# A change to a kernel

A Trainium2 kernel in Tile for eight cores. Each change is traced through the code before it is run; then its result is given, and at the end why.

## The inputs

From the reference program:

~~~python
D_MODEL = 1024
BATCH = 1
SEQ = 1024
DEPTH = 1
CHUNK = 64
RNN_WIDTH = 1024
RNN_HEADS = 8
RNN_HEAD_DIM = RNN_WIDTH // RNN_HEADS
CONV_WIDTH = 4
LRU_C = 8.0
SGU_WIDTH = 1024
SGU_GROUPS = 8
SGU_GROUP_DIM = SGU_WIDTH // SGU_GROUPS
SGU_BLOCK = 2 * CHUNK
D_FF = 3 * D_MODEL
FFN_CONV_WIDTH = 3
N_BRANCHES = 2
N_MOD = 6
EPS = 1e-6
IN_COLS = 2 * RNN_WIDTH + 2 * SGU_WIDTH + N_BRANCHES * D_MODEL
kernel_name = "hybrid_rglru_sgu_convffn_block"
_drawn_inputs = setup_float32
def setup_float32(seed: int = 0) -> dict:
    key = jax.random.key(0)
    ks = jax.random.split(key, 26)
    def nrm(k, shape, scale):
        return jax.random.normal(k, shape, jnp.float32) * scale
    a_c = jax.random.uniform(ks[12], (DEPTH, RNN_WIDTH), jnp.float32, 0.9, 0.999)
    s = a_c ** (1.0 / LRU_C)
    lru_lambda = jnp.log(s) - jnp.log1p(-s)
    return {
        "x": nrm(ks[0], (BATCH, SEQ, D_MODEL), 1.0),
        "c": nrm(ks[1], (BATCH, D_MODEL), 1.0),
        "w_ada": nrm(ks[2], (DEPTH, D_MODEL, N_MOD * D_MODEL), D_MODEL ** -0.5),
        "b_ada": nrm(ks[3], (DEPTH, N_MOD * D_MODEL), 0.02),
        "norm_mix_g": 1.0 + nrm(ks[4], (DEPTH, D_MODEL), 0.05),
        "w_in": nrm(ks[5], (DEPTH, D_MODEL, IN_COLS), D_MODEL ** -0.5),
        "rnn_conv_w": nrm(ks[6], (DEPTH, CONV_WIDTH, RNN_WIDTH), CONV_WIDTH ** -0.5),
        "rnn_conv_b": nrm(ks[7], (DEPTH, RNN_WIDTH), 0.02),
        "lru_w_a": nrm(ks[8], (DEPTH, RNN_HEADS, RNN_HEAD_DIM, RNN_HEAD_DIM), RNN_HEAD_DIM ** -0.5),
        "lru_b_a": nrm(ks[9], (DEPTH, RNN_WIDTH), 0.02),
        "lru_w_x": nrm(ks[10], (DEPTH, RNN_HEADS, RNN_HEAD_DIM, RNN_HEAD_DIM), RNN_HEAD_DIM ** -0.5),
        "lru_b_x": nrm(ks[11], (DEPTH, RNN_WIDTH), 0.02),
        "lru_lambda": lru_lambda,
        "sgu_ln_g": 1.0 + nrm(ks[13], (DEPTH, SGU_WIDTH), 0.05),
        "sgu_ln_b": nrm(ks[14], (DEPTH, SGU_WIDTH), 0.02),
        "sgu_w_s": nrm(ks[15], (DEPTH, SGU_GROUPS, SGU_BLOCK, SGU_BLOCK), SGU_BLOCK ** -0.5),
        "sgu_b_s": 1.0 + nrm(ks[16], (DEPTH, SGU_GROUPS, SGU_BLOCK), 0.1),
        "w_branch_a": nrm(ks[17], (DEPTH, RNN_WIDTH, D_MODEL), RNN_WIDTH ** -0.5),
        "w_branch_b": nrm(ks[18], (DEPTH, SGU_WIDTH, D_MODEL), SGU_WIDTH ** -0.5),
        "w_out": nrm(ks[19], (DEPTH, D_MODEL, D_MODEL), D_MODEL ** -0.5),
        "norm_ffn_g": 1.0 + nrm(ks[20], (DEPTH, D_MODEL), 0.05),
        "w_up": nrm(ks[21], (DEPTH, D_MODEL, 2 * D_FF), D_MODEL ** -0.5),
        "ffn_conv_w": nrm(ks[22], (DEPTH, FFN_CONV_WIDTH, 2 * D_FF), FFN_CONV_WIDTH ** -0.5),
        "ffn_conv_b": nrm(ks[23], (DEPTH, 2 * D_FF), 0.02),
        "w_down": nrm(ks[24], (DEPTH, D_FF, D_MODEL), D_FF ** -0.5),
        "norm_final_g": 1.0 + nrm(ks[25], (D_MODEL,), 0.05),
    }
def setup_float32(seed=0):
    import zlib
    import numpy as np
    out = dict(_drawn_inputs(seed))
    spreads = {}
    factors = {'lru_b_a': 38.301,
     'lru_b_x': 8.0,
     'sgu_ln_g': 6.996,
     'sgu_ln_b': 28.588,
     'ffn_conv_b': 6.072,
     'rnn_conv_b': 3.577,
     'sgu_b_s': 3.564,
     'norm_ffn_g': 2.725}
    for name, (base, spread) in spreads.items():
        noise = np.random.default_rng([zlib.crc32(name.encode()), seed]).standard_normal(out[name].shape)
        drawn = base * np.exp(spread * noise) if base else spread * noise
        out[name] = __import__('jax').numpy.asarray(drawn.astype(out[name].dtype))
    for name, factor in factors.items():
        out[name] = (out[name] * factor).astype(out[name].dtype)
    return out
def setup_inputs():
    return {k: jnp.asarray(v).astype(jnp.bfloat16) for k, v in setup_float32(0).items()}
~~~

## The kernel

This version passes the check below.

~~~python
from concourse import mybir, bass, masks
from concourse.libnrt import PhysicalAddress, get_dma_mask_from_physical, logical_to_physical_core_id
BF = mybir.dt.bfloat16
F32 = mybir.dt.float32
AF = mybir.ActivationFunctionType
OP = mybir.AluOpType
SH = ("core_a", "core_b", "hbm")
EPS = 1e-6
def input_shard_spec():
    return {
        "rnn_conv_w": (None, None, SH),
        "rnn_conv_b": (None, SH),
        "lru_w_a": (None, SH, None, None),
        "lru_b_a": (None, SH),
        "lru_w_x": (None, SH, None, None),
        "lru_b_x": (None, SH),
        "lru_lambda": (None, SH),
        "sgu_ln_g": (None, SH),
        "sgu_ln_b": (None, SH),
        "sgu_w_s": (None, SH, None, None),
        "sgu_b_s": (None, SH, None),
    }
def kernel(tc, ins, outs):
    nc = tc.nc
    V, S, G, T = nc.vector, nc.scalar, nc.gpsimd, nc.tensor
    out = outs[0]
    def bc(ap, shape):
        return ap.to_broadcast(shape)
    def dep(later, earlier, reason):
        tc.add_manual_dep(
            later.ins, earlier.ins.name,
            mybir.DependencyInfo(mybir.DependencyClass.Sync, mybir.DependencyReason.DATA), reason=reason)
    with tc.sbuf_pool(name="sb", bufs=1) as pool, tc.psum_pool(name="ps", bufs=1) as pp, \
            tc.manual_schedule():
        def tl(shape, dt=BF, name=None, tag=None, bufs=None):
            kw = {}
            if tag is not None:
                kw["tag"] = tag
            if bufs is not None:
                kw["bufs"] = bufs
            return pool.tile(shape, dt, name=name, **kw)
        cnt = [0]
        def ps(tag="mm", shape=(128, 512), bufs=None, dt=F32):
            bufs = {"mm": 5, "bb": 2, "sm": 1}[tag]
            cnt[0] += 1
            return pp.tile(list(shape), dt, name=f"p{cnt[0]}_{tag}", tag=tag, bufs=bufs)
        e0r = tl([128, 8, 2], F32, "e0r")
        e1r = tl([128, 8, 4], F32, "e1r")
        str_ = [tl([128, 8, 24], F32, f"str{w}") for w in range(2)]
        yar = [tl([128, 8, 64], BF, f"yar{w}") for w in range(2)]
        ubr = [tl([128, 8, 64], BF, f"ubr{w}") for w in range(2)]
        tgr = [tl([128, 8, 2, 64], BF, f"tgr{w}") for w in range(2)]
        H2 = [tl([128, 8, 8, 64], BF, f"H2{w}") for w in range(2)]
        acr = [[tl([128, 8, 64], BF, f"acr{w}{j}") for j in range(3)] for w in range(2)]
        shared = [e0r, e1r, *str_, *yar, *ubr, *tgr, *H2, *acr[0], *acr[1]]
        with tc.collective(replica_groups=[list(range(8))], shared_outs=[s[:] for s in shared], sems=26) as cc:
            si = [0]
            def xch(dst, src, a2a):
                sem = cc.sems[si[0]]
                si[0] += 1
                if a2a:
                    pat = dict(rearrange="R p S f -> S p R f")
                else:
                    pat = dict(repeat="R p f -> S p R f")
                inc = cc.remote_dma_broadcast_einops(dst, src, remote_sem=sem, **pat)
                cc.wait_inc(sem, inc, acquire=[dst])
                return cc.last_trigger
            inflight = []
            def load(dst, src, nbytes, lim=1100000):
                d_ = nc.sync.dma_start(out=dst, in_=src)
                tot = nbytes
                for e, nb in reversed(inflight):
                    tot += nb
                    if tot > lim:
                        dep(d_, e, "bounded load depth")
                        break
                inflight.append((d_, nbytes))
                return d_
            X = ins["x"][0]
            wada = ins["w_ada"][0].rearrange("(k p) c -> p k c", p=128)
            bada = ins["b_ada"][0].rearrange("(a p) -> a p", p=128)
            win = ins["w_in"][0].rearrange("(k p) c -> p k c", p=128)
            rowsL = tl([9, 128], BF, "rowsL")
            rowsE = tl([10, 128], BF, "rowsE")
            rowsA = tl([7, 128], BF, "rowsA")
            rowsB = tl([2, 128], BF, "rowsB")
            rowsC = tl([20, 128], BF, "rowsC")
            fcr = tl([4, 2, 384], BF, "fcr")
            lwa = tl([128, 128], BF, "lwa")
            lwx = tl([128, 128], BF, "lwx")
            ws = tl([128, 128], BF, "ws")
            bsr = tl([1, 128], BF, "bsr")
            fcw = ins["ffn_conv_w"][0].rearrange("t (s c) -> t s c", s=2)
            fcb = ins["ffn_conv_b"][:, :].rearrange("t (s c) -> t s c", s=2)
            xo = tl([128, 1024], BF, "xo")
            xo_src = X.rearrange("(w t) d -> w t d", w=2)
            S.dma_start(out=rowsL[0:8, :], in_=ins["c"][0].rearrange("(a p) -> a p", p=128))
            S.dma_start(out=rowsL[8:9, :], in_=ins["lru_lambda"][:, :])
            S.dma_start(out=rowsE[0:8, :], in_=ins["norm_mix_g"][0].rearrange("(a p) -> a p", p=128))
            S.dma_start(out=rowsA[0:4, :], in_=ins["rnn_conv_w"][0])
            pid = nc.sync.partition_id()
            for w in range(2):
                load(xo[w * 64:(w + 1) * 64, :], xo_src[w, bass.ds(pid * 64, 64), :], 131072)
            ada1 = tl([128, 8, 256], BF, "ada1", tag="ada", bufs=2)
            for hh in range(2):
                load(ada1[:, 4 * hh:4 * hh + 4, :], wada[:, 4 * hh:4 * hh + 4, bass.ds(pid * 256, 256)], 262144,
                     lim=2000000)
            nc.sync.dma_start(out=rowsE[8:10, :], in_=bada[bass.ds(pid * 2, 2), :])
            w_sec = {}
            winT = tl([128, 6144], BF, "winT", tag="win")
            def load_sec(nm, base, width):
                o = {"xr": 0, "zv": 1024, "gr": 2048, "zu": 3072, "g": 4096}[nm]
                w_sec[nm] = winT[:, o:o + 8 * width].rearrange("p (k c) -> p k c", k=8)
                return [load(w_sec[nm][:, 4 * h:4 * h + 4, :], win[:, 4 * h:4 * h + 4, bass.ds(pid * width + base, width)],
                             256000) for h in range(2)]
            load_sec("xr", 0, 128)
            first_w = load_sec("zv", 3072, 128)[1]
            nc.sync.dma_start(out=lwa[:], in_=ins["lru_w_a"][0, 0])
            nc.sync.dma_start(out=lwx[:], in_=ins["lru_w_x"][0, 0])
            nc.sync.dma_start(out=ws[:], in_=ins["sgu_w_s"][0, 0])
            load_sec("gr", 1024, 128)
            load_sec("g", 4096, 256)
            second_w = load_sec("zu", 2048, 128)[0]
            nc.sync.dma_start(out=rowsC[0:8, :], in_=ins["norm_ffn_g"][0].rearrange("(a p) -> a p", p=128))
            nc.sync.dma_start(out=rowsC[8:16, :], in_=ins["norm_final_g"][:].rearrange("(a p) -> a p", p=128))
            nc.sync.dma_start(out=rowsC[16:20, :], in_=bada[bass.ds(pid * 4 + 16, 4), :])
            nc.sync.dma_start(out=fcr[0:3], in_=fcw[:, :, bass.ds(pid * 384, 384)])
            nc.sync.dma_start(out=fcr[3:4], in_=fcb[:, :, bass.ds(pid * 384, 384)])
            def load_big(src, nm, tag):
                wt = tl([128, 8, 1024], BF, nm, tag=tag)
                s = src.rearrange("(k p) c -> p k c", p=128)
                for i in range(8):
                    load(wt[:, i, :], s[:, i, :], 262144)
                return wt
            ada2 = []
            for hh in range(2):
                a2 = tl([128, 8, 256], BF, f"ada2{hh}", tag="ada", bufs=2)
                for h in range(2):
                    load(a2[:, 4 * h:4 * h + 4, :],
                         wada[:, 4 * h:4 * h + 4, bass.ds(pid * 512 + 2048 + hh * 256, 256)], 262144)
                ada2.append(a2)
            wB = load_big(ins["w_branch_b"][0], "wB", "wb")
            wA = load_big(ins["w_branch_a"][0], "wA", "wa")
            wO = load_big(ins["w_out"][0], "wO", "wo")
            wup = ins["w_up"][0].rearrange("(k p) (s c) -> p k s c", p=128, s=2)
            wu = tl([128, 8, 2, 384], BF, "wu")
            for kk in range(4):
                for s_ in range(2):
                    load(wu[:, 2 * kk:2 * kk + 2, s_, :], wup[:, 2 * kk:2 * kk + 2, s_, bass.ds(pid * 384, 384)],
                         200000)
            ones = tl([128, 512], BF, "ones")
            V.memset(ones[:], 1.0)
            identf = tl([128, 128], F32, "identf")
            masks.make_identity(nc, identf[:])
            ident = tl([128, 128], BF, "ident")
            V.tensor_copy(ident[:], identf[:])
            tril = tl([128, 128], BF, "tril")
            masks.make_lower_triangular(nc, tril[:])
            mhalf = tl([128, 4], F32, "mhalf")
            V.memset(mhalf[:], -0.5)
            epst = tl([128, 1], F32, "epst")
            V.memset(epst[:], EPS)
            dmy = tl([128, 2], F32, "dmy")
            V.memset(dmy[:], 0.5)
            for i, nm in enumerate(["rnn_conv_b", "lru_b_a", "lru_b_x"]):
                G.dma_start(out=rowsA[4 + i:5 + i, :], in_=ins[nm][:, :])
            for i, nm in enumerate(["sgu_ln_g", "sgu_ln_b"]):
                G.dma_start(out=rowsB[i:1 + i, :], in_=ins[nm][:, :])
            G.dma_start(out=bsr[:], in_=ins["sgu_b_s"][0])
            def warm(n):
                p = ps("mm")
                for _ in range(n):
                    T.matmul(p[:], ones[:, 0:128], ones[:], start=True, stop=True)
            S.activation(dmy[:, 1:2], dmy[:, 0:1], AF.Gelu_apprx_tanh)
            warm(4)
            pL = ps("sm", bufs=2, dt=BF, shape=(128, 32))
            T.transpose(pL[:, 0:9], rowsL[:], ident[0:9, 0:9])
            colL = tl([128, 9], F32, "colL")
            V.tensor_copy(colL[:], pL[:, 0:9])
            th = tl([128, 8], F32, "th")
            S.activation(th[:], colL[:, 0:8], AF.Tanh, scale=0.5)
            cact = tl([128, 8], BF, "cact")
            V.scalar_tensor_tensor(cact[:], th[:], 1.0, colL[:, 0:8], OP.add, OP.mult)
            warm(7)
            pA = ps("sm", bufs=2, dt=BF, shape=(128, 32))
            T.transpose(pA[:, 0:10], rowsE[:], ident[0:10, 0:10])
            colE = tl([128, 10], F32, "colE")
            sqj = tl([128, 1024], BF, "sqj", tag="F", bufs=3)
            ssq = tl([128, 2], F32, "ssq")
            V.scalar_tensor_tensor(sqj[:, 0:512], xo[:, 0:512], 1.0, xo[:, 0:512], OP.mult, OP.mult,
                                   accum_out=ssq[:, 0:1])
            S.activation(sqj[:, 512:1024], xo[:, 512:1024], AF.Square, accum_out=ssq[:, 1:2])
            V.tensor_scalar(ssq[:, 0:1], ssq[:, 0:1], 1.0 / 1024, EPS, OP.mult, OP.add)
            V.scalar_tensor_tensor(ssq[:, 0:1], ssq[:, 1:2], 1.0 / 1024, ssq[:, 0:1], OP.mult, OP.add)
            G.tensor_tensor(ssq[:, 0:1], ssq[:, 0:1], mhalf[:, 0:1], OP.pow)
            dg = tl([128, 128], BF, "dg")
            V.tensor_scalar(dg[:], ident[:], ssq[:, 0:1], None, OP.mult)
            V.tensor_copy(colE[:], pA[:, 0:10])
            def ada_mm(wt, psum, n, col0):
                for q in range(n):
                    for k in range(8):
                        T.matmul(psum[:, col0 + q:col0 + q + 1], wt[:, k, q * 128:(q + 1) * 128], cact[:, k:k + 1],
                                 start=(k == 0), stop=(k == 7))
            e0s = tl([128, 2], F32, "e0s")
            xn = [tl([128, 8, 64], BF, f"xn{w}", tag="xn", bufs=2) for w in range(2)]
            def own_t(w):
                pn = [ps(t, shape=(128, 256)) for t in ("bb", "mm")]
                for k in range(8):
                    T.matmul(pn[k // 4][:, (k % 4) * 64:(k % 4 + 1) * 64], xo[:, k * 128:(k + 1) * 128],
                             dg[:, w * 64:(w + 1) * 64], start=True, stop=True)
                S.activation(xn[w][:, 0:4, :], pn[0][:].rearrange("p (a b) -> p a b", b=64), AF.Copy)
                return V.tensor_copy(xn[w][:, 4:8, :], pn[1][:].rearrange("p (a b) -> p a b", b=64))
            def own_send(w):
                for h in range(2):
                    xch(H2[w][:, :, 4 * h:4 * h + 4, :].rearrange("p r k t -> p r (k t)"),
                        xn[w][:, 4 * h:4 * h + 4, :].rearrange("p k t -> p (k t)"), False)
            pm1 = ps("sm", bufs=2, shape=(128, 8))
            ada_mm(ada1, pm1, 2, 0)
            n0_op = own_t(0)
            V.scalar_tensor_tensor(e0s[:], pm1[:, 0:2], 0.5, colE[:, 8:10], OP.mult, OP.add)
            n1_op = own_t(1)
            xch(e0r[:], e0s[:], False)
            own_send(0)
            own_send(1)
            dep(first_w, n0_op, "exchange first")
            dep(second_w, n1_op, "exchange first")
            sp = tl([128, 1], F32, "sp")
            S.activation(dmy[:, 1:2], dmy[:, 0:1], AF.Softplus)
            S.activation(sp[:], colL[:, 8:9], AF.Softplus, scale=-1.0)
            gd = tl([128, 1], F32, "gd")
            S.activation(gd[:], colL[:, 8:9], AF.Gelu_apprx_tanh)
            sp2 = tl([128, 1], F32, "sp2")
            V.tensor_scalar(sp2[:], sp[:], 2.0, None, OP.mult)
            sp4 = tl([128, 1], F32, "sp4")
            V.tensor_scalar(sp4[:], sp[:], -4.0, None, OP.mult)
            warm(12)
            A1 = tl([128, 8], F32, "A1")
            B1 = tl([128, 8], F32, "B1")
            V.scalar_tensor_tensor(A1[:].rearrange("p (a b) -> p a b", b=2), e0r[:, 4:8, :], 1.0,
                                   colE[:, 0:8].rearrange("p (a b) -> p a b", b=2), OP.add, OP.mult)
            V.tensor_copy(B1[:].rearrange("p (a b) -> p a b", b=2), e0r[:, 0:4, :])
            hcar = tl([128, 1], F32, "hcar")
            hTs = {}
            def modulate(w, k, eng):
                h_ = tl([128, 512], BF, f"hT{w}{k}", tag=f"hT{k}", bufs=2)
                src = H2[w][:, :, k, :]
                dst = h_[:].rearrange("p (r t) -> p r t", t=64)
                if eng is S:
                    S.activation(dst, src, AF.Identity, bias=B1[:, k:k + 1], scale=A1[:, k:k + 1])
                else:
                    eng.tensor_scalar(dst, src, A1[:, k:k + 1], B1[:, k:k + 1], OP.mult, OP.add)
                hTs.setdefault(w, {})[k] = h_
            def sec_mm(w, nm, c0=0):
                p = ps("mm")
                for k in range(8):
                    T.matmul(p[:], w_sec[nm][:, k, c0:c0 + 128], hTs[w][k][:], start=(k == 0), stop=(k == 7))
                return p
            st8 = {0: {}, 1: {}}
            hx = tl([128, 3], F32, "hx")
            hh = tl([128, 3], F32, "hh")
            def rnn_halo():
                V.tensor_scalar(hh[:], hx[:], cw[0], None, OP.mult)
                V.scalar_tensor_tensor(hh[:, 0:2], hx[:, 1:3], cw[1], hh[:, 0:2], OP.mult, OP.add)
                V.scalar_tensor_tensor(hh[:, 0:1], hx[:, 2:3], cw[2], hh[:, 0:1], OP.mult, OP.add)
            def rnn_mm(w):
                p = sec_mm(w, "xr")
                c1 = tl([128, 512], BF, f"c1{w}", tag="c1")
                S.activation(c1[:], p[:], AF.Identity, bias=cb, scale=cw[3])
                st8[w]["px"], st8[w]["c1"] = p, c1
            def rnn_cv(w):
                p, c1 = st8[w]["px"], st8[w]["c1"]
                xc = tl([128, 512], BF, f"xc{w}", tag="xc")
                if w == 1:
                    V.tensor_tensor(c1[:, 0:3], c1[:, 0:3], hh[:], OP.add)
                V.scalar_tensor_tensor(c1[:, 1:512], p[:, 0:511], cw[2], c1[:, 1:512], OP.mult, OP.add)
                V.scalar_tensor_tensor(c1[:, 2:512], p[:, 0:510], cw[1], c1[:, 2:512], OP.mult, OP.add)
                V.scalar_tensor_tensor(xc[:, 3:512], p[:, 0:509], cw[0], c1[:, 3:512], OP.mult, OP.add)
                V.tensor_copy(xc[:, 0:3], c1[:, 0:3])
                if w == 0:
                    V.tensor_copy(hx[:], p[:, 509:512])
                st8[w]["xc"] = xc
            def zv_mm(w):
                p = ps("mm")
                hT = hTs[w]
                for t in range(4):
                    for k in range(8):
                        T.matmul(p[:, t * 128:(t + 1) * 128], hT[k][:, t * 128:(t + 1) * 128], w_sec["zv"][:, k, :],
                                 start=(k == 0), stop=(k == 7))
                v = tl([128, 4, 128], BF, f"v{w}", tag="v", bufs=2)
                S.activation(v[:].rearrange("p a b -> p (a b)"), p[:], AF.Gelu_apprx_tanh)
                st8[w]["v"] = v
            def zv_stats(w):
                v = st8[w]["v"]
                st = tl([128, 24], F32, f"st{w}", tag="st", bufs=2)
                for t in range(4):
                    V.bn_stats(st[:, t * 6:(t + 1) * 6], v[:, t, :])
                xch(str_[w][:], st[:], False)
            def rnn_b(w):
                d = st8[w]
                xc = d["xc"]
                pr = ps("mm")
                T.matmul(pr[:], lwa[:], xc[:], start=True, stop=True)
                pi = ps("mm")
                T.matmul(pi[:], lwx[:], xc[:], start=True, stop=True)
                tr = tl([128, 512], F32, f"tr{w}", tag="tr")
                ti = tl([128, 512], BF, f"ti{w}", tag="ti")
                t_ = tl([128, 512], F32, f"t{w}", tag="t_")
                S.activation(tr[:], pr[:], AF.Tanh, bias=hba[:, 0:1], scale=0.5)
                S.activation(ti[:], pi[:], AF.Tanh, bias=hba[:, 1:2], scale=0.5)
                S.activation(t_[:], tr[:], AF.Tanh, bias=sp2[:], scale=sp2[:])
                V.scalar_tensor_tensor(ti[:], ti[:], 1.0, xc[:], OP.add, OP.mult)
                d.update(tr=tr, ti=ti, t_=t_)
            def rnn_exp(w):
                tr = st8[w]["tr"]
                S.activation(tr[:], tr[:], AF.Exp, bias=sp4[:], scale=sp4[:])
            def rnn_act(w):
                d = st8[w]
                tr, t_ = d["tr"], d["t_"]
                S.activation(t_[:], t_[:], AF.Sqrt, scale=0.25)
            def rnn_c1(w):
                d = st8[w]
                V.scalar_tensor_tensor(d["t_"][:], d["tr"][:], 1.0, d["t_"][:], OP.add, OP.mult)
                V.tensor_tensor(d["t_"][:], d["t_"][:], d["ti"][:], OP.mult)
            def rnn_c2(w):
                d = st8[w]
                h = tl([128, 512], F32, f"h{w}", tag="h")
                init = 0.0 if w == 0 else hcar[:]
                V.tensor_tensor_scan(h[:], d["tr"][:], d["t_"][:], init, OP.mult, OP.add)
                d["h"] = h
            def rnn_c3(w):
                d = st8[w]
                h = d["h"]
                yg = tl([128, 8, 64], BF, f"yg{w}", tag="yg", bufs=1)
                (G, V)[w].tensor_tensor(yg[:].rearrange("p a b -> p (a b)"), h[:], d["gr"][:], OP.mult)
                xch(yar[w][:], yg[:], True)
                if w == 0:
                    V.tensor_copy(hcar[:], h[:, 511:512])
            def sec(w, nm, c0=0, key=None):
                st8[w]["p" + (key or nm)] = sec_mm(w, nm, c0)
            def gelu_of(w, nm):
                g = tl([128, 512], BF, f"{nm}_{w}", tag=f"gl{nm}", bufs=2)
                S.activation(g[:], st8[w]["p" + nm][:], AF.Gelu_apprx_tanh)
                st8[w][nm] = g
            def gate_mm(w, b):
                sec(w, "g", b * 128, f"g{b}")
            def gate_act(w, b):
                if b == 0:
                    st8[w]["tg"] = tl([128, 8, 2, 64], BF, f"tg{w}", tag="tg", bufs=1)
                tg = st8[w]["tg"]
                p = st8[w][f"pg{b}"]
                S.activation(tg[:, :, b, :], p[:].rearrange("p (s f) -> p s f", f=64), AF.Tanh, scale=0.5)
                if b == 1:
                    xch(tgr[w][:].rearrange("p s b f -> p s (b f)"), tg[:].rearrange("p s b f -> p s (b f)"), True)
            def sgu_norm1(w):
                mv = tl([128, 4, 2], F32, f"mv{w}", tag="mv")
                rs = tl([128, 4], F32, f"rs{w}", tag="rs")
                for t in range(4):
                    V.bn_aggr(mv[:, t, :], str_[w][:, :, t * 6:(t + 1) * 6])
                V.tensor_scalar(rs[:], mv[:, :, 1], EPS, None, OP.add)
                G.tensor_tensor(rs[:], rs[:], mhalf[:], OP.pow)
                st8[w]["mv"], st8[w]["rs"] = mv, rs
            def sgu_norm2(w):
                v, mv, rs = st8[w]["v"], st8[w]["mv"], st8[w]["rs"]
                for t in range(4):
                    G.tensor_scalar(v[:, t, :], v[:, t, :], mv[:, t, 0:1], rs[:, t:t + 1], OP.subtract, OP.mult)
            def mix_mm(w):
                v = st8[w]["v"]
                p = ps("mm")
                for t in range(4):
                    T.matmul(p[:, t * 128:(t + 1) * 128], v[:, t, :], wsT[:], start=True, stop=True)
                st8[w]["pmix"] = p
            def mix_ev(w):
                p = st8[w]["pmix"]
                sg = tl([128, 512], BF, f"sg{w}", tag="sg")
                V.scalar_tensor_tensor(sg[:].rearrange("p (a b) -> p a b", b=128),
                                       p[:].rearrange("p (a b) -> p a b", b=128), lng,
                                       bc(Cb[:, None, :], [128, 4, 128]), OP.mult, OP.add)
                ub = tl([128, 8, 64], BF, f"ub{w}", tag="ub", bufs=1)
                V.tensor_tensor(ub[:].rearrange("p a b -> p (a b)"), sg[:], st8[w]["zu"][:], OP.mult)
                xch(ubr[w][:], ub[:], True)
            for k, e_ in enumerate((V, S, V, G, V, S, V, V)):
                modulate(0, k, e_)
            pP = ps("sm", dt=BF, shape=(128, 16))
            T.transpose(pP[:, 0:7], rowsA[:], ident[0:7, 0:7])
            T.transpose(pP[:, 8:10], rowsB[:], ident[0:2, 0:2])
            colA = tl([128, 10], F32, "colA")
            V.tensor_copy(colA[:], pP[:, 0:10])
            cw = [colA[:, i:1 + i] for i in range(4)]
            cb = colA[:, 4:5]
            lng, lnb = colA[:, 8:9], colA[:, 9:10]
            hba = tl([128, 2], F32, "hba")
            V.tensor_scalar(hba[:], colA[:, 5:7], 0.5, None, OP.mult)
            rnn_mm(0)
            rnn_cv(0)
            rnn_halo()
            zv_mm(0)
            zv_stats(0)
            sec(0, "gr")
            gelu_of(0, "gr")
            rnn_b(0)
            V.tensor_tensor(ws[:], ws[:], tril[:], OP.mult)
            pW = ps("sm", dt=BF, shape=(128, 128))
            T.transpose(pW[:], ws[:], ident[:])
            wsT = tl([128, 128], BF, "wsT")
            V.tensor_copy(wsT[:], pW[:])
            gate_mm(0, 0)
            pC = ps("sm", bufs=2, shape=(128, 256))
            T.matmul(pC[:, 0:128], ones[:, 0:128], wsT[:], start=True, stop=True)
            T.matmul(pC[:, 128:256], ones[0:1, 0:128], bsr[:], start=True, stop=True)
            Cb = tl([128, 128], F32, "Cb")
            V.tensor_copy(Cb[:], pC[:, 128:256])
            V.scalar_tensor_tensor(Cb[:], pC[:, 0:128], lnb, Cb[:], OP.mult, OP.add)
            for k, e_ in enumerate((G, G, G, G, V, V, V, V)):
                modulate(1, k, e_)
            gate_act(0, 0)
            gate_mm(0, 1)
            sgu_norm1(0)
            gate_act(0, 1)
            sgu_norm2(0)
            rnn_exp(0)
            sec(0, "zu")
            pD = ps("sm", bufs=2, dt=BF, shape=(128, 64))
            T.transpose(pD[:, 0:20], rowsC[:], ident[0:20, 0:20])
            for i in range(6):
                T.transpose(pD[:, 20 + 4 * i:24 + 4 * i], fcr[:, i // 3, (i % 3) * 128:(i % 3 + 1) * 128],
                            ident[0:4, 0:4])
            colC = tl([128, 44], F32, "colC")
            V.tensor_copy(colC[:], pD[:, 0:44])
            xoT = tl([128, 8, 2, 64], BF, "xoT")
            pX = ps("bb", dt=BF, shape=(128, 1024), bufs=2)
            for k in range(8):
                T.transpose(pX[:, k * 128:(k + 1) * 128], xo[:, k * 128:(k + 1) * 128], ident[:])
            V.tensor_copy(xoT[:].rearrange("p k w t -> p (k w t)"), pX[:])
            rnn_mm(1)
            rnn_act(0)
            gelu_of(0, "zu")
            mix_mm(0)
            rnn_cv(1)
            rnn_c1(0)
            rnn_c2(0)
            rnn_c3(0)
            zv_mm(1)
            mix_ev(0)
            zv_stats(1)
            sec(1, "gr")
            gelu_of(1, "gr")
            rnn_b(1)
            rnn_exp(1)
            rnn_act(1)
            sec(1, "zu")
            gelu_of(1, "zu")
            pm2 = ps("sm", bufs=2, shape=(128, 8))
            for hh in range(2):
                ada_mm(ada2[hh], pm2, 2, 2 * hh)
            e1s = tl([128, 4], F32, "e1s")
            V.scalar_tensor_tensor(e1s[:], pm2[:, 0:4], 0.5, colC[:, 16:20], OP.mult, OP.add)
            xch(e1r[:], e1s[:], False)
            x2 = [tl([128, 8, 64], F32, f"x2{w}") for w in range(2)]
            r64 = lambda a: a.rearrange("p (a b) -> p a b", b=64)
            f3 = lambda a: a.rearrange("p a b c -> p (a b) c")
            def ws_half(p, wt, rhs, h):
                for m in range(4):
                    for k in range(8):
                        T.matmul(p[:, m * 64:(m + 1) * 64], wt[:, k, (4 * h + m) * 128:(4 * h + m + 1) * 128],
                                 rhs[:, k, :], start=(k == 0), stop=(k == 7))
            mp = {}
            hs = (slice(0, 4), slice(4, 8))
            def branch_mm(w, b, halves=(0, 1)):
                for h in halves:
                    p = ps(("bb", "mm")[h], shape=(128, 256))
                    ws_half(p, (wA, wB)[b], (yar, ubr)[b][w], h)
                    mp[(w, b, h)] = r64(p[:])
            mpart = {}
            def merge(w, b, last):
                tg = f3(tgr[w][:, 4 * b:4 * b + 4])
                m1 = tl([128, 8, 64], F32, f"m{b}{w}", tag="F", bufs=3)
                mpart[(w, b)] = m1
                if last:
                    mp[w] = tl([128, 8, 64], BF, f"mm{w}", tag="m", bufs=2)
                for i, h in enumerate(hs):
                    V.scalar_tensor_tensor(m1[:, h, :], tg[:, h, :], 1.0, mp[(w, b, i)], OP.add, OP.mult)
                    if last:
                        V.tensor_tensor(mp[w][:, h, :], m1[:, h, :], mpart[(w, 1 - b)][:, h, :], OP.add)
            def outproj(w):
                po = [ps(t, shape=(128, 256)) for t in ("bb", "mm")]
                for ph in ((0, 0), (0, 1), (1, 0), (1, 1)):
                    kh, mh = ph
                    for m in range(4):
                        for k in range(4 * kh, 4 * kh + 4):
                            T.matmul(po[mh][:, m * 64:(m + 1) * 64],
                                     wO[:, k, (4 * mh + m) * 128:(4 * mh + m + 1) * 128], mp[w][:, k, :],
                                     start=(m == 0 and k == 0), stop=(k == 7), skip_group_check=True)
                mp[(w, "o")] = po
            def addres(dst, po, gate, res, sq, nm):
                for i, h in enumerate(hs):
                    t1 = tl([128, 4, 64], F32, f"{nm}{i}", tag="H", bufs=2)
                    V.tensor_tensor(t1[:], r64(po[i][:]), bc(gate[:, h, None], [128, 4, 64]), OP.mult)
                    V.tensor_tensor(dst[:, h, :], t1[:], res[:, h, :], OP.add)
                    S.activation(sq[:, h, :], dst[:, h, :], AF.Square)
            def resid(w):
                sq = tl([128, 8, 64], BF, f"sq{w}", tag="sq", bufs=2)
                addres(x2[w], mp[(w, "o")], hg1, xoT[:, :, w, :], sq, f"bt{w}")
                mp[(w, "sq")] = sq
            def ymul(w):
                y = tl([128, 8, 64], F32, f"y{w}", tag="F", bufs=3)
                V.tensor_tensor(y[:], x2[w][:], bc(A2[:, :, None], [128, 8, 64]), OP.mult)
                mp[(w, "y")] = y
            def ssum(w):
                p = ps("sm", bufs=2, shape=(128, 66))
                sq = mp[(w, "sq")]
                for k in range(8):
                    T.matmul(p[0:64, 64:65], sq[:, k, :], ones[:, 0:1], start=(k == 0), stop=(k == 7))
                rv = tl([64, 1], F32, f"rv{w}", tag="rv", bufs=2)
                V.tensor_scalar(rv[:], p[0:64, 64:65], 1.0 / 1024, EPS, OP.mult, OP.add)
                G.tensor_tensor(rv[:], rv[:], mhalf[0:64, 0:1], OP.pow)
                mp[(w, "ss")] = (p, rv)
            def rdiag(w):
                dd = tl([64, 64], BF, f"dd{w}", tag="dd", bufs=2)
                V.tensor_scalar(dd[:], ident[0:64, 0:64], mp[(w, "ss")][1][:], None, OP.mult)
                mp[(w, "dd")] = dd
            def h2_(w):
                p = mp[(w, "ss")][0]
                y = mp[(w, "y")]
                T.matmul(p[:, 0:64], ones[0:64, 0:128], mp[(w, "dd")][:], start=True, stop=True)
                V.tensor_tensor(y[:], y[:], bc(p[:, None, 0:64], [128, 8, 64]), OP.mult)
                h2 = tl([128, 8, 64], BF, f"h2{w}", tag="h2", bufs=1)
                V.tensor_tensor(h2[:], y[:], bc(B2[:, :, None], [128, 8, 64]), OP.add)
                xch(H2[w][:].rearrange("p r k t -> p r (k t)"), h2[:].rearrange("p k t -> p (k t)"), False)
            branch_mm(0, 1)
            sgu_norm1(1)
            sgu_norm2(1)
            hg1 = tl([128, 8], F32, "hg1")
            A2 = tl([128, 8], F32, "A2")
            B2 = tl([128, 8], F32, "B2")
            g2 = tl([128, 8], F32, "g2")
            r4 = lambda a: a.rearrange("p (a b) -> p a b", b=4)
            V.tensor_scalar(r4(hg1[:]), e1r[:, 0:2, :], 0.5, None, OP.mult)
            V.tensor_copy(r4(B2[:]), e1r[:, 2:4, :])
            V.scalar_tensor_tensor(r4(A2[:]), e1r[:, 4:6, :], 1.0, r4(colC[:, 0:8]), OP.add, OP.mult)
            V.tensor_copy(r4(g2[:]), e1r[:, 6:8, :])
            gate_mm(1, 0)
            gate_act(1, 0)
            rnn_c1(1)
            merge(0, 1, False)
            rnn_c2(1)
            branch_mm(0, 0)
            merge(0, 0, True)
            rnn_c3(1)
            outproj(0)
            resid(0)
            mix_mm(1)
            mix_ev(1)
            gate_mm(1, 1)
            ssum(0)
            ymul(0)
            gate_act(1, 1)
            rdiag(0)
            branch_mm(1, 0, (0,))
            h2_(0)
            branch_mm(1, 0, (1,))
            merge(1, 0, False)
            branch_mm(1, 1)
            merge(1, 1, True)
            outproj(1)
            resid(1)
            wD = [None] * 3
            def load_down(j, tag):
                wt = tl([128, 8, 1024], BF, f"wD{j}", tag=tag)
                s = ins["w_down"][0].rearrange("(r j p) c -> j p r c", j=3, p=128)
                for i in range(8):
                    load(wt[:, i, :], s[j, :, i, :], 262144)
                wD[j] = wt
            load_down(0, "wa")
            load_down(1, "wb")
            load_down(2, "wo")
            halo = [None] * 6
            zbs, cvs = {}, {}
            cc4 = lambda i, t: colC[:, 20 + 4 * i + t:21 + 4 * i + t]
            def up_mm(w, j, s_):
                i = s_ * 3 + j
                n = 6 * w + 2 * j + s_
                p = ps("mm")
                for k in range(8):
                    T.matmul(p[:], wu[:, k, s_, j * 128:(j + 1) * 128], H2[w][:, :, k, :],
                             start=(k == 0), stop=(k == 7))
                a = tl([128, 512], BF, f"fa{w}{i}", tag=["c1", "xc", "ti", "fa"][n % 4])
                S.activation(a[:], p[:], AF.Identity, bias=cc4(i, 3), scale=cc4(i, 2))
                zbs[(w, i)] = (p, a)
            def up_cv(w, j, s_):
                i = s_ * 3 + j
                p, a = zbs[(w, i)]
                if w == 1:
                    V.scalar_tensor_tensor(a[:, 0:1], halo[i][:, 1:2], cc4(i, 1), a[:, 0:1], OP.mult, OP.add)
                    V.scalar_tensor_tensor(a[:, 0:2], halo[i][:], cc4(i, 0), a[:, 0:2], OP.mult, OP.add)
                V.scalar_tensor_tensor(a[:, 1:512], p[:, 0:511], cc4(i, 1), a[:, 1:512], OP.mult, OP.add)
                V.scalar_tensor_tensor(a[:, 2:512], p[:, 0:510], cc4(i, 0), a[:, 2:512], OP.mult, OP.add)
                if w == 0:
                    halo[i] = tl([128, 2], F32, f"halo{i}")
                    V.tensor_copy(halo[i][:], p[:, 510:512])
                cvs[(w, i)] = a
            def up_gelu(w, j):
                g = tl([128, 512], BF, f"fg{w}{j}", tag=["sg", "fg"][(3 * w + j) % 2])
                S.activation(g[:], cvs[(w, j)][:], AF.Gelu_apprx_tanh)
                cvs[(w, j, "g")] = g
            def up_mul(w, j):
                ac = tl([128, 8, 64], BF, f"ac{w}{j}", tag="ac", bufs=3)
                V.tensor_tensor(ac[:].rearrange("p a b -> p (a b)"), cvs[(w, j, "g")][:], cvs[(w, 3 + j)][:], OP.mult)
                xch(acr[w][j][:], ac[:], True)
            def phaseC(w, j):
                up_mm(w, j, 0)
                up_cv(w, j, 0)
                up_mm(w, j, 1)
                up_gelu(w, j)
                up_cv(w, j, 1)
                up_mul(w, j)
            def down(p, w, j):
                for h in range(2):
                    for m in range(4):
                        for k in range(8):
                            T.matmul(p[h][:, m * 64:(m + 1) * 64],
                                     wD[j][:, k, (4 * h + m) * 128:(4 * h + m + 1) * 128], acr[w][j][:, k, :],
                                     start=(j == 0 and m == 0 and k == 0), stop=(j == 2 and k == 7),
                                     skip_group_check=True)
            def final_a(w, p):
                x3 = tl([128, 8, 64], BF, f"x3{w}", tag="m", bufs=2)
                sq = tl([128, 8, 64], BF, f"fsq{w}", tag="sq", bufs=2)
                addres(x3, p, g2, x2[w], sq, f"ft{w}")
                return x3, sq
            def final_b(w, x3, sq):
                pt = ps("mm")
                p2 = ps("sm", bufs=2, shape=(128, 8))
                for k in range(8):
                    hf, kk = k // 4, k % 4
                    T.matmul(pt[hf * 64:(hf + 1) * 64, kk * 128:(kk + 1) * 128], x3[:, k, :], dgF[:, k, :],
                             start=True, stop=True)
                for hf in range(2):
                    for k in range(8):
                        T.matmul(p2[hf * 64:(hf + 1) * 64, 0:1], sq[:, k, :], ones[:, 0:1],
                                 start=(k == 0), stop=(k == 7))
                rv = tl([128, 1], F32, f"frv{w}", tag="frv", bufs=2)
                S.activation(rv[:], p2[:, 0:1], AF.Sqrt, bias=epst[:], scale=1.0 / 1024)
                V.reciprocal(rv[:], rv[:])
                o = tl([128, 512], BF, f"o{w}", tag="o", bufs=1)
                S.activation(o[:, 0:256], pt[:, 0:256], AF.Copy, scale=rv[:])
                V.tensor_scalar(o[:, 256:512], pt[:, 256:512], rv[:], None, OP.mult)
                fr = H2[w][:].rearrange("p r k t -> p r (k t)")
                near, far = cc.sems[si[0]], cc.sems[si[0] + 1]
                si[0] += 2
                for arm in tc.SwitchCoreId([mybir.EngineType.Pool], n=256):
                    rank = arm.logical % 8
                    phys = [logical_to_physical_core_id(arm.logical - rank + r, arm.node_id_4, trn_type="TRN2")
                            for r in range(8)]
                    mask = [get_dma_mask_from_physical(p_, phys[0]) for p_ in phys]
                    pa = PhysicalAddress.from_phys(phys[0])
                    if rank == 0:
                        for sem, rr, in ((near, range(1, 4)), (far, range(4, 8))):
                            cc.wait_inc(sem, sum(bin(mask[r]).count("1") for r in rr),
                                        acquire=[fr[:, rr[0]:rr[-1] + 1, :]])
                    else:
                        cc.remote_dma(fr[:, rank, :], o[:], remote_sem=(near, far)[rank // 4], pid=pa.pnc,
                                      routing_id=pa.rid, dma_engine_mask=mask[rank])
                for src, r0, r1 in ((o[:, None, :], 0, 1), (fr[:, 1:4, :], 1, 4), (fr[:, 4:8, :], 4, 8)):
                    for hf in range(2):
                        dst = out[0, w * 512 + r0 * 64:w * 512 + r1 * 64, hf * 512:(hf + 1) * 512].rearrange(
                            "(r i) c -> i r c", i=64)
                        (nc.sync, nc.scalar)[hf * w].dma_start(out=dst, in_=src[hf * 64:(hf + 1) * 64])
            up_mm(0, 0, 0)
            ssum(1)
            ymul(1)
            up_cv(0, 0, 0)
            rdiag(1)
            up_mm(0, 0, 1)
            up_gelu(0, 0)
            h2_(1)
            up_cv(0, 0, 1)
            up_mul(0, 0)
            dgF = tl([128, 8, 128], BF, "dgF")
            for k in range(8):
                G.tensor_scalar(dgF[:, k, :], ident[:], colC[:, 8 + k:9 + k], None, OP.mult)
            phaseC(0, 1)
            phaseC(0, 2)
            phaseC(1, 0)
            phaseC(1, 1)
            pd0 = [ps(t, shape=(128, 256)) for t in ("bb", "mm")]
            down(pd0, 0, 0)
            phaseC(1, 2)
            down(pd0, 0, 1)
            down(pd0, 0, 2)
            f0 = final_a(0, pd0)
            pd1 = [ps(t, shape=(128, 256)) for t in ("bb", "mm")]
            down(pd1, 1, 0)
            final_b(0, *f0)
            down(pd1, 1, 1)
            down(pd1, 1, 2)
            f1 = final_a(1, pd1)
            final_b(1, *f1)
~~~

## The check

Each version is built for the chip and then run in the instruction-level simulator with its race detector on. The run must end, and the outputs must be finite and agree with the reference within bounds. A version can fail by a data race, a semaphore race, a deadlock, NaN or inf, wrong values, a read of memory that it has not written, or a refusal by the build. The simulator fills memory that was never written with NaN and refuses most reads of bytes that still belong to an earlier tile. Tile gives a tile its slot at its first write; tiles of one tag take their slots in the order in which the code first writes them, while other ready work may be reordered; a deadlock over slots is found when the kernel is built.

## Change 1, to the kernel above

~~~diff
--- before.py
+++ after.py
@@ -96,8 +96,6 @@
             xo_src = X.rearrange("(w t) d -> w t d", w=2)
             S.dma_start(out=rowsL[0:8, :], in_=ins["c"][0].rearrange("(a p) -> a p", p=128))
             S.dma_start(out=rowsL[8:9, :], in_=ins["lru_lambda"][:, :])
-            S.dma_start(out=rowsE[0:8, :], in_=ins["norm_mix_g"][0].rearrange("(a p) -> a p", p=128))
-            S.dma_start(out=rowsA[0:4, :], in_=ins["rnn_conv_w"][0])
             pid = nc.sync.partition_id()
             for w in range(2):
                 load(xo[w * 64:(w + 1) * 64, :], xo_src[w, bass.ds(pid * 64, 64), :], 131072)
@@ -105,6 +103,7 @@
             for hh in range(2):
                 load(ada1[:, 4 * hh:4 * hh + 4, :], wada[:, 4 * hh:4 * hh + 4, bass.ds(pid * 256, 256)], 262144,
                      lim=2000000)
+            nc.sync.dma_start(out=rowsE[0:8, :], in_=ins["norm_mix_g"][0].rearrange("(a p) -> a p", p=128))
             nc.sync.dma_start(out=rowsE[8:10, :], in_=bada[bass.ds(pid * 2, 2), :])
             w_sec = {}
             winT = tl([128, 6144], BF, "winT", tag="win")
@@ -118,7 +117,7 @@
             nc.sync.dma_start(out=lwa[:], in_=ins["lru_w_a"][0, 0])
             nc.sync.dma_start(out=lwx[:], in_=ins["lru_w_x"][0, 0])
             nc.sync.dma_start(out=ws[:], in_=ins["sgu_w_s"][0, 0])
-            load_sec("gr", 1024, 128)
+            gr_w = load_sec("gr", 1024, 128)[1]
             load_sec("g", 4096, 256)
             second_w = load_sec("zu", 2048, 128)[0]
             nc.sync.dma_start(out=rowsC[0:8, :], in_=ins["norm_ffn_g"][0].rearrange("(a p) -> a p", p=128))
@@ -164,9 +163,7 @@
             V.memset(dmy[:], 0.5)
             for i, nm in enumerate(["rnn_conv_b", "lru_b_a", "lru_b_x"]):
                 G.dma_start(out=rowsA[4 + i:5 + i, :], in_=ins[nm][:, :])
-            for i, nm in enumerate(["sgu_ln_g", "sgu_ln_b"]):
-                G.dma_start(out=rowsB[i:1 + i, :], in_=ins[nm][:, :])
-            G.dma_start(out=bsr[:], in_=ins["sgu_b_s"][0])
+            G.dma_start(out=rowsA[0:4, :], in_=ins["rnn_conv_w"][0])
             def warm(n):
                 p = ps("mm")
                 for _ in range(n):
@@ -182,20 +179,16 @@
             cact = tl([128, 8], BF, "cact")
             V.scalar_tensor_tensor(cact[:], th[:], 1.0, colL[:, 0:8], OP.add, OP.mult)
             warm(7)
-            pA = ps("sm", bufs=2, dt=BF, shape=(128, 32))
-            T.transpose(pA[:, 0:10], rowsE[:], ident[0:10, 0:10])
             colE = tl([128, 10], F32, "colE")
             sqj = tl([128, 1024], BF, "sqj", tag="F", bufs=3)
             ssq = tl([128, 2], F32, "ssq")
-            V.scalar_tensor_tensor(sqj[:, 0:512], xo[:, 0:512], 1.0, xo[:, 0:512], OP.mult, OP.mult,
+            V.scalar_tensor_tensor(sqj[:, 0:512], xo[:, 0:512], 1.0 / 1024, xo[:, 0:512], OP.mult, OP.mult,
                                    accum_out=ssq[:, 0:1])
-            S.activation(sqj[:, 512:1024], xo[:, 512:1024], AF.Square, accum_out=ssq[:, 1:2])
-            V.tensor_scalar(ssq[:, 0:1], ssq[:, 0:1], 1.0 / 1024, EPS, OP.mult, OP.add)
-            V.scalar_tensor_tensor(ssq[:, 0:1], ssq[:, 1:2], 1.0 / 1024, ssq[:, 0:1], OP.mult, OP.add)
+            S.activation(sqj[:, 512:1024], xo[:, 512:1024], AF.Square, scale=1.0 / 32, accum_out=ssq[:, 1:2])
+            V.scalar_tensor_tensor(ssq[:, 0:1], ssq[:, 0:1], EPS, ssq[:, 1:2], OP.add, OP.add)
             G.tensor_tensor(ssq[:, 0:1], ssq[:, 0:1], mhalf[:, 0:1], OP.pow)
             dg = tl([128, 128], BF, "dg")
             V.tensor_scalar(dg[:], ident[:], ssq[:, 0:1], None, OP.mult)
-            V.tensor_copy(colE[:], pA[:, 0:10])
             def ada_mm(wt, psum, n, col0):
                 for q in range(n):
                     for k in range(8):
@@ -210,20 +203,26 @@
                              dg[:, w * 64:(w + 1) * 64], start=True, stop=True)
                 S.activation(xn[w][:, 0:4, :], pn[0][:].rearrange("p (a b) -> p a b", b=64), AF.Copy)
                 return V.tensor_copy(xn[w][:, 4:8, :], pn[1][:].rearrange("p (a b) -> p a b", b=64))
-            def own_send(w):
+            def own_send(w, after=None):
                 for h in range(2):
-                    xch(H2[w][:, :, 4 * h:4 * h + 4, :].rearrange("p r k t -> p r (k t)"),
-                        xn[w][:, 4 * h:4 * h + 4, :].rearrange("p k t -> p (k t)"), False)
+                    t_ = xch(H2[w][:, :, 4 * h:4 * h + 4, :].rearrange("p r k t -> p r (k t)"),
+                             xn[w][:, 4 * h:4 * h + 4, :].rearrange("p k t -> p (k t)"), False)
+                    if h == 0 and after is not None:
+                        dep(t_, after, "loads first")
+            n0_op = own_t(0)
             pm1 = ps("sm", bufs=2, shape=(128, 8))
             ada_mm(ada1, pm1, 2, 0)
-            n0_op = own_t(0)
+            pA = ps("mm", dt=BF, shape=(128, 32))
+            T.transpose(pA[:, 0:10], rowsE[:], ident[0:10, 0:10])
+            V.tensor_copy(colE[:], pA[:, 0:10])
             V.scalar_tensor_tensor(e0s[:], pm1[:, 0:2], 0.5, colE[:, 8:10], OP.mult, OP.add)
             n1_op = own_t(1)
             xch(e0r[:], e0s[:], False)
             own_send(0)
-            own_send(1)
+            for i, nm in enumerate(["sgu_ln_g", "sgu_ln_b"]):
+                G.dma_start(out=rowsB[i:1 + i, :], in_=ins[nm][:, :])
+            G.dma_start(out=bsr[:], in_=ins["sgu_b_s"][0])
             dep(first_w, n0_op, "exchange first")
-            dep(second_w, n1_op, "exchange first")
             sp = tl([128, 1], F32, "sp")
             S.activation(dmy[:, 1:2], dmy[:, 0:1], AF.Softplus)
             S.activation(sp[:], colL[:, 8:9], AF.Softplus, scale=-1.0)
@@ -380,11 +379,11 @@
                 xch(ubr[w][:], ub[:], True)
             for k, e_ in enumerate((V, S, V, G, V, S, V, V)):
                 modulate(0, k, e_)
+            own_send(1, gr_w)
             pP = ps("sm", dt=BF, shape=(128, 16))
             T.transpose(pP[:, 0:7], rowsA[:], ident[0:7, 0:7])
-            T.transpose(pP[:, 8:10], rowsB[:], ident[0:2, 0:2])
             colA = tl([128, 10], F32, "colA")
-            V.tensor_copy(colA[:], pP[:, 0:10])
+            V.tensor_copy(colA[:, 0:7], pP[:, 0:7])
             cw = [colA[:, i:1 + i] for i in range(4)]
             cb = colA[:, 4:5]
             lng, lnb = colA[:, 8:9], colA[:, 9:10]
@@ -399,10 +398,12 @@
             gelu_of(0, "gr")
             rnn_b(0)
             V.tensor_tensor(ws[:], ws[:], tril[:], OP.mult)
-            pW = ps("sm", dt=BF, shape=(128, 128))
-            T.transpose(pW[:], ws[:], ident[:])
+            pW = ps("sm", dt=BF, shape=(128, 136))
+            T.transpose(pW[:, 0:128], ws[:], ident[:])
+            T.transpose(pW[:, 128:130], rowsB[:], ident[0:2, 0:2])
             wsT = tl([128, 128], BF, "wsT")
-            V.tensor_copy(wsT[:], pW[:])
+            V.tensor_copy(wsT[:], pW[:, 0:128])
+            V.tensor_copy(colA[:, 8:10], pW[:, 128:130])
             gate_mm(0, 0)
             pC = ps("sm", bufs=2, shape=(128, 256))
             T.matmul(pC[:, 0:128], ones[:, 0:128], wsT[:], start=True, stop=True)
~~~

### Trace

1. The diff, hunk by hunk.
 - `rowsE[0:8]` and `rowsA[0:4]` loads leave the S queue. `rowsE[0:8]` goes to `nc.sync` after `ada1`, and `rowsA[0:4]` goes to G.
 - `gr_w` names the second "gr" load.
 - The `rowsB` and `bsr` loads move on G to after `own_send(0)`.
 - `pA` moves from tag "sm" to "mm", and its transpose and `colE` copy come after `ada_mm`.
 - The sum of squares carries the 1/1024 inside the squaring ops, so one V op goes.
 - `own_t(0)` precedes `ada_mm`.
 - `own_send(1, gr_w)` moves after `modulate(0, ...)` with a new `dep`, and `dep(second_w, n1_op)` goes.
 - `pP` carries only the `rowsA` transpose, and `colA[:, 0:7]` is copied.
 - `pW` grows to 136 BF columns, takes the `rowsB` transpose, and feeds `colA[:, 8:10]`.

2. Moved small loads: who writes before the first read? `rowsE` has two writers, partitions 0-7 and 8-9, both on `nc.sync` and both traced before `T.transpose(pA[:, 0:10], rowsE[:], ...)`. `rowsA` has 4 rows plus 3 single rows, all on G, before the `pP` transpose. Queue order alone does not order DMA completion, but Tile gives the transpose a wait on each writer through the tile's access history. The row ranges are disjoint, so completion order among the writers is immaterial. All 10 and all 7 rows are written.

3. The `rowsB` rows 0 and 1 and `bsr` are now issued after `own_send(0)`. First reads are `T.transpose(pW[:, 128:130], rowsB[:], ...)` and the `pC` matmul with `bsr[:]`, both much later in the text. G holds no instruction before these loads that needs `rowsB` or `bsr`, so no loop forms there.

4. Arithmetic of the norm. V computes (x · 1/1024) · x over columns 0-511 with a sum into `ssq[:, 0:1]`. S computes Square(x/32) = x²/1024 over 512-1023 into `ssq[:, 1:2]`. Then `(ssq0 + EPS) + ssq1` is mean plus EPS, the same as the old value. Is the bf16 `sqj` a loss? It is a scratch output that nothing reads, and the ScalarE accumulator adds fp32 results. The power −0.5 follows as before. Values agree.

5. PSUM slots. `ps` overrides bufs with 5, 2 and 1, eight banks in all. "mm" first writes now run: warm(4) slot 0, warm(7) slot 1, `own_t(0)` slot 2, `pA` slot 3, `own_t(1)` slot 4, warm(12) back to slot 0. Slot 0's first user is only written by TensorE, so its release is met long before. "bb" takes `own_t(0)` in 0 and `own_t(1)` in 1. "sm" goes `pL`, `pm1`, `pP`, `pW`, `pC`. `pm1` needs the `colL` copy of `pL`, which V issues earlier. `pP` needs `e0s`, which reads `pm1`, and that is earlier on V too.

6. Can T and V now wait on each other? T order: `own_t(0)`, `ada_mm`, `pA` transpose, `own_t(1)`. V order: `dg`, `n0_op`, `colE`, `e0s`, `n1_op`. Each V item after `dg` needs a T item at the same or an earlier place in the list, and no T item needs a later V item. On SP, the halves of "zv" come after `rowsE`; `first_w` waits for `n0_op`, which needs `xo`, `dg` and the first matmuls, none of them behind `first_w`. `ada1` and both `rowsE` pieces are also ahead of it. No cycle.

7. The new edge. `dep(t_, after, "loads first")` makes the h = 0 trigger wait for `gr_w`. Does `gr_w` depend on anything behind that trigger? Its chain is the bounded-depth loads xr, zv, gr, plus `first_w` on `n0_op`. `n0_op` needs only local data, so the edge goes one way. `t_` comes from `return cc.last_trigger`, a value the old code returned but did not use; whether that object carries `.ins` is not printed. The naming and the helper's shape suggest an instruction, but this remains unproved.

8. Semaphore numbering. Before: e0r 0, own_send(0) 1 and 2, own_send(1) 3 and 4, then `zv_stats(0)` 5. After: `modulate` calls no `xch`, so own_send(1) still takes 3 and 4 and `zv_stats(0)` still 5. The total is unchanged against `sems=26`, and each semaphore has one wait for its own increment.

9. Does the late `own_send(1)` leave any read of `H2[1]` early? The first reader is `modulate(1, k, ...)`, after the `pC` block, and `cc.wait_inc(sem, inc, acquire=[dst])` comes before it in trace order. A core reaching the new place has waited for `H2[0]` from its peers (e.g. `modulate(0, 3, G)`), and every peer sends that in `own_send(0)`, ahead of its own second send. So no core waits for a peer that waits for it.

10. Reuse of `H2[1]` by `h2_(1)`: a peer needs this core's `tgr[1]` first through `merge(1, ...)`, and that is sent after `gate_mm(1, 1)` has consumed all eight `hTs[1]` tiles. The overwrite stays ordered after the `modulate(1)` reads. `xn` has two slots and no third user, so the later read of `xn[1]` by the DMA meets no new owner.

11. Removed `dep(second_w, n1_op)`: did it protect bytes? "zu" lands at `winT` columns 3072-4095, first written there, and `n1_op` touches `xn[1]` and a PSUM tile. It paced loads only.

12. `pP` transpose of 7 columns: a 2-byte transpose writes slots in pairs, and the PSUM page of the Trainium skill says the odd last one is paired with zero, so column 7 is zeroed. It lies inside the 16-column tile. `colA` column 7 is now unwritten; readers use 0-3, 4, `5:7`, 8 and 9, so nobody reads it.

13. `pW`: 128 columns end at byte 256, so 128:130 is one aligned word, and 136 BF columns fit one bank. The second transpose clears bits but not data, per the same page, so `pW[:, 0:128]` survives. V copies both pieces. `lnb` is read in the second `Cb` op, after the `colA[:, 8:10]` copy on V; `lng` is read later in `mix_ev`. `pC` takes the "sm" slot after both copies, which precede the V ops reading `pC`. Types and base partitions are ordinary.

14. Weighing. No failure follows from the printed lines. The riskiest new access is the delayed receive into `H2[1]`, closed by `cc.wait_inc(..., acquire=[dst])` ahead of `modulate(1, ...)`. The residual doubt is the unseen `cc.last_trigger` used in a dependency, together with G loads now placed between remote sends. The forecast is a pass.

Verdict before the run: it passes the check (chance of passing: 82 in 100).

### Result

The version passed the check.

## Why change 1 passed

A near version deadlocked:

~~~text
concourse.bass_interp.DeadlockException: Deadlock detected!
Tile p7_sm_291 (needed by I-292, InstMatmult from kernel.py::216) is waiting for a slot of tag 'sm' of pool 'ps' (bufs=1); all of that tag's slots are held by p6_sm_274.
Tile wD0_1222 (needed by I-1223, InstDMACopy from kernel.py::70) is waiting for a slot of tag 'wa' of pool 'sb' (bufs=1); all of that tag's slots are held by wA_179.
If the tiles on a line above must be live at the same time, raise bufs= for their tag or give some of them another tag.
Core 0, ins I-293, InstTensorCopy from kernel.py::217 deadlocked waiting for instruction I-292, InstMatmult from kernel.py::216 to complete in instruction I-293
[cut]
~~~

From that version to this one:

~~~diff
--- before.py
+++ after.py
@@ -213,5 +213,5 @@
             pm1 = ps("sm", bufs=2, shape=(128, 8))
             ada_mm(ada1, pm1, 2, 0)
-            pA = ps("sm", bufs=2, dt=BF, shape=(128, 32))
+            pA = ps("mm", dt=BF, shape=(128, 32))
             T.transpose(pA[:, 0:10], rowsE[:], ident[0:10, 0:10])
             V.tensor_copy(colE[:], pA[:, 0:10])
~~~

The easiest break was the slot of tag "sm". `ps` replaces every passed `bufs=2` by `{"mm": 5, "bb": 2, "sm": 1}[tag]`, so "sm" has one slot. After the change `pm1` is first written by `ada_mm(ada1, pm1, 2, 0)`, and its only reader is the `e0s` instruction, which also reads `colE[:, 8:10]`. `colE` is copied from `pA`, whose transpose comes after `ada_mm`. So `pm1` and `pA` must be live together.

`pA = ps("mm", dt=BF, shape=(128, 32))` keeps this right. "mm" has five slots, and `pA` is its fourth user, after `warm(4)`, `warm(7)` and one tile of `own_t(0)`.

With `pA` in "sm" the near version closes a cycle: `pA` waits for `pm1`'s slot, the release of `pm1` waits for `e0s`, `e0s` waits for `colE`, and `colE` waits for `pA`. The message reports two of these links: `p7_sm_291` (`pA`, the seventh `ps` call) waits with `bufs=1`, held by `p6_sm_274` (`pm1`), and I-293, the `colE` copy at line 217 of the hunk, waits for I-292, the transpose at line 216. The other two links are read from the code. The `wD0_1222` line is likely a consequence, since in that stuck run the readers of `wA` do not finish and its slot is not released.

The kernel before the change had `pA` in "sm" safely: it was written and copied to `colE` before `pm1` was first written. The rule comes from the code's `bufs` table and the message.

On a chip. No chip run of this version is shown, and a pass in the simulator leaves that open.

The trace in hindsight. The forecast was right. Steps 5 and 6 decided it. Step 5 saw that `ps` overrides the passed counts with 5, 2 and 1, and put `pA` in the fourth "mm" slot. Step 6 ordered `ada_mm`, the `pA` transpose, `colE` and `e0s` without a cycle. The trace did not spell out that `pm1` and `pA` are live together, which makes the tag essential, and it named the receive into `H2[1]` as riskiest.

The recount of `xch` calls plus the final `near` and `far` pairs gives 26, equal to `sems=26`.

Step 7 rested on the unprinted type of `cc.last_trigger`. The pass settles that doubt, and also the doubt about G loads between sends.

To carry over. When a change delays the first use of one PSUM tile past another of the same tag, take the real slot count from the allocation helper, not the call, and check whether the first tile's last reader needs data that passes through the second.
